# A change to a kernel

A Trainium2 kernel in Tile for eight cores. Each change is traced through the code before it is run; then its result is given, and at the end why.

## The inputs

From the reference program:

~~~python
D_MODEL = 1024
BATCH = 1
SEQ = 512
DEPTH = 1
HEAD_DIM = 64
RWKV_HEADS = 12
RWKV_WIDTH = RWKV_HEADS * HEAD_DIM
DECAY_LORA = 64
ICLR_LORA = 64
GATE_LORA = 128
ATTN_GROUPS = ((128, 1), (512, 4), (2048, 16))
HEADS_PER_GROUP = 4
ATTN_HEADS = HEADS_PER_GROUP * len(ATTN_GROUPS)
ATTN_WIDTH = ATTN_HEADS * HEAD_DIM
ATTN_OUT_WIDTH = HEADS_PER_GROUP * HEAD_DIM
ATTN_BLOCK = 128
ROPE_THETA = 10000.0
D_FF = -(-8 * D_MODEL // (3 * 256)) * 256
SHIFT_WIDTH = 3 * RWKV_WIDTH + DECAY_LORA + ICLR_LORA + GATE_LORA
IN_WIDTH = SHIFT_WIDTH + 3 * ATTN_WIDTH + 2 * D_MODEL
NORM_EPS = 1e-6
GN_EPS = 64e-5
kernel_name = "hybrid_rwkv7_dilated_attn_gated_block"
_drawn_inputs = setup_float32
def setup_float32(seed: int = 0) -> dict:
    key = jax.random.key(0)
    ks = iter(jax.random.split(key, 32))
    f32 = jnp.float32
    nrm = lambda shape, sc: jax.random.normal(next(ks), shape, f32) * sc
    L, D, RW = DEPTH, D_MODEL, RWKV_WIDTH
    return {
        "x": nrm((BATCH, SEQ, D), 1.0),
        "c": nrm((BATCH, D), 1.0),
        "w_ada": nrm((L, D, 6 * D), 0.5 * D ** -0.5),
        "b_ada": nrm((L, 6 * D), 0.02),
        "g_pre_mix": 1.0 + nrm((L, D), 0.05),
        "g_post_mix": 1.0 + nrm((L, D), 0.05),
        "w_in": nrm((L, D, IN_WIDTH), D ** -0.5),
        "mu_shift": jax.random.uniform(next(ks), (L, SHIFT_WIDTH), f32, 0.0, 1.0),
        "w0": jax.random.uniform(next(ks), (L, RW), f32, -5.0, -0.5),
        "w2": nrm((L, DECAY_LORA, RW), 0.1 * DECAY_LORA ** -0.5),
        "a0": nrm((L, RW), 0.5),
        "a2": nrm((L, ICLR_LORA, RW), 0.5 * ICLR_LORA ** -0.5),
        "g2": nrm((L, GATE_LORA, RW), GATE_LORA ** -0.5),
        "k_k": 0.85 + nrm((L, RW), 0.05),
        "k_a": 1.0 + nrm((L, RW), 0.05),
        "r_k": nrm((L, RWKV_HEADS, HEAD_DIM), 0.1),
        "lnx_w": 1.0 + nrm((L, RW), 0.05),
        "lnx_b": nrm((L, RW), 0.02),
        "w_a": nrm((L, RW, D), RW ** -0.5),
        "w_b": nrm((L, ATTN_OUT_WIDTH, D), ATTN_OUT_WIDTH ** -0.5),
        "w_out": nrm((L, D, D), D ** -0.5),
        "g_pre_ffn": 1.0 + nrm((L, D), 0.05),
        "g_post_ffn": 1.0 + nrm((L, D), 0.05),
        "w_ffn_in": nrm((L, D, 2 * D_FF), D ** -0.5),
        "w_ffn_out": nrm((L, D_FF, D), D_FF ** -0.5),
    }
def setup_float32(seed=0):
    import zlib
    import numpy as np
    out = dict(_drawn_inputs(seed))
    spreads = {}
    factors = {'g_post_mix': 3.384,
     'w2': 8.0,
     'k_k': 3.272,
     'k_a': 2.807,
     'lnx_w': 4.983,
     'lnx_b': 8.0,
     'g_pre_ffn': 2.806,
     'g_post_ffn': 4.11}
    for name, (base, spread) in spreads.items():
        noise = np.random.default_rng([zlib.crc32(name.encode()), seed]).standard_normal(out[name].shape)
        drawn = base * np.exp(spread * noise) if base else spread * noise
        out[name] = __import__('jax').numpy.asarray(drawn.astype(out[name].dtype))
    for name, factor in factors.items():
        out[name] = (out[name] * factor).astype(out[name].dtype)
    return out
def setup_inputs():
    return {k: jnp.asarray(v).astype(jnp.bfloat16) for k, v in setup_float32(0).items()}
~~~

## The kernel

This version passes the check below. Parts that the changes do not touch are left out, as marked.

~~~python
import numpy as np
import ml_dtypes
from concourse import mybir
import concourse.bass as bass
import concourse.tile as tile
AF = mybir.ActivationFunctionType
OP = mybir.AluOpType
BF = mybir.dt.bfloat16
F32 = mybir.dt.float32
U16 = mybir.dt.uint16
GROUPS = [list(range(8))]
LN2 = 0.6931471805599453
def input_shard_spec():
    return {}
def _consts():
    p = np.arange(128)[:, None]
    q = np.arange(128)[None, :]
    ident = (p == q).astype(np.float32)
    ones2 = (p // 64 == q // 64).astype(np.float32)
    pair = (p % 64 == q % 64).astype(np.float32)
    i2 = (p % 64 == np.arange(64)[None, :]).astype(np.float32)
    c64 = np.arange(64)[None, :]
    up_s = (c64 > p % 64).astype(np.float32)
    lo_s = (c64 < p % 64).astype(np.float32)
    ones = np.ones((128, 128), np.float32)
    cent = ident - ones2 / 64.0
    ca = np.concatenate([ident, ones2, ones2 / 64.0, pair / 1024.0, i2, up_s, lo_s, ones, cent], 1)
    inv = 10000.0 ** (-np.arange(32, dtype=np.float64) / 32)
    def rope(t):
        ang = t[..., None] * inv
        c, s = np.cos(ang), np.sin(ang)
        return np.concatenate([c, c], -1), np.concatenate([-s, s], -1)
    sa = np.arange(128)
    tk = 4 * sa[:, None] + np.arange(4)[None, :]
    cck, ssk = rope(tk.astype(np.float64))
    m = np.arange(128)
    NEG = -1e30
    m1 = np.where(m[None, :] <= m[:, None], 0.0, NEG)
    m2 = np.where((m[None, :] <= m[:, None]) & ((m[:, None] - m[None, :]) % 4 == 0), 0.0, NEG)
    cb = np.concatenate([cck.reshape(128, 256), ssk.reshape(128, 256), m1, m2], 1)
    co = []
    for par in range(2):
        to = 4 * m[:, None] + 2 * np.arange(2)[None, :] + par
        cco, sso = rope(to.astype(np.float64))
        keys = tk.T.reshape(-1)
        d = to[:, :, None] - keys[None, None, :]
        m0 = np.where((d >= 0) & (d <= 128), 0.0, NEG)
        co.append(np.concatenate([cco.reshape(128, 128), sso.reshape(128, 128), m0.reshape(128, 1024)], 1))
    b = lambda a: np.ascontiguousarray(a).astype(ml_dtypes.bfloat16)
    return b(ca), b(cb), b(np.stack(co))
def kernel(tc, ins, outs, dbg=None):
    nc = tc.nc
    ca_np, cb_np, co_np = _consts()
    ca_d = nc.inline_tensor(ca_np, name="cst_a")
    cb_d = nc.inline_tensor(cb_np, name="cst_b")
    co_d = nc.inline_tensor(co_np, name="cst_o")
    x = ins["x"][0]
    w_in = ins["w_in"][0].rearrange("(k p) n -> p k n", p=128)
    w_ada = ins["w_ada"][0].rearrange("(p k) n -> p k n", p=128)
    pid = nc.sync.partition_id()
    off = (pid // 2) * 192 + (pid % 2) * 64
    par = pid % 2
    jh = (pid // 2) * 64
    parp = nc.gpsimd.partition_id() % 2
    pidt = nc.tensor.partition_id()
    from contextlib import ExitStack
    with ExitStack() as es:
        sb = es.enter_context(tc.sbuf_pool(name="sb", bufs=1))
        pa = es.enter_context(tc.psum_pool(name="pa", bufs=4))
        psx = [tc.psum_pool(name="ps0", bufs=4)]
        ps = [psx[0].__enter__()]
        def swap_ps(name, bufs):
            if psx[0] is not None:
                psx[0].__exit__(None, None, None)
            psx[0] = tc.psum_pool(name=name, bufs=bufs)
            ps[0] = psx[0].__enter__()
        TAGS = dict(h2a0="hTo", fa0="xn", rcv0="xt", rcv1="wao", fa1="wae", h2a1="xn", zg="lnn", part="hT", wf="wr", x1="P", prod="tw",
                    wo0="xt", wo1="xn", w2f="ada2", wb="ada1", h2n="sq", h2T="rn", mT="na", YTr="fk", yl0="yl0", su0="enP", su1="ta", su2="tg",
                    fo="kkn", jkz="jk", jkx="jk", jkf="jk", junk2="junk")
        def T(shape, dt, name, bufs=1):
            tag = TAGS.get(name, name)
            if name[:2] in ("Qn", "Sn"):
                tag, bufs = name[:3], 2
            if name[:3] == "tmp":
                tag, bufs = "tmp", 2
            if tag in ("junk", "jk"):
                bufs = 2
            return sb.tile(shape, dt, name=name, tag=tag, bufs=bufs)
        def PS(name):
            return ps[0].tile([128, 512], F32, name=name, tag="bank")
        def PW(name):
            return ps[0].tile([128, 2, 512], F32, name=name, tag="wide")
        def PA(name):
            return pa.tile([128, 512], F32, name=name, tag="abank")
        act = nc.scalar.activation
        pre0 = nc.scalar.preload_act_table_set("exp_and_others")
        crow = T([128, 8], BF, "crow")
        nc.sync.dma_start(crow[:], ins["c"][0].rearrange("(p k) -> p k", p=128))
        xt = T([128, 4, 1024], BF, "xt")
        xv = x.rearrange("(i p) d -> p i d", p=128)
        ada1 = T([128, 8, 256], BF, "ada1")
        rows = lambda n: ins[n][0].rearrange("(k p) -> k p", p=128)
        ca = T([128, 960], BF, "ca")
        prA = T([56, 128], BF, "prA")
        for i in range(4):
            if i == 1:
                nc.sync.dma_start(ada1[:], w_ada[:, :, bass.ds(pid * 256, 256)])
            nc.sync.dma_start(xt[:, i, :], xv[:, i, :])
        nc.sync.dma_start(ca[:, 0:128], ca_d[:, 0:128])
        nc.sync.dma_start(prA[0:48, :], rows("b_ada"))
        nc.sync.dma_start(prA[48:56, :], rows("g_pre_mix"))
        wr = T([128, 8, 640], BF, "wr")
        sm = T([128, 2], F32, "sm")
        mus = ins["mu_shift"][0]
        prB = T([12, 128], BF, "prB")
        prC = T([24, 128], BF, "prC")
        def loads2():
            nc.vector.tensor_copy(wr[:, 0, 384:386], sm[:])
            nc.sync.dma_start(wr[:, :, 384:640], w_in[:, :, 2304:2560])
            nc.sync.dma_start(wr[:, :, 128:256], w_in[:, :, bass.ds(off + 768, 128)])
            nc.sync.dma_start(prB[0:3, :], mus[0:2304].rearrange("(s n) -> s n", n=768)[:, bass.ds(off, 128)])
            nc.sync.dma_start(prB[3:5, :], mus[2304:2560].rearrange("(k p) -> k p", p=128))
            sl = lambda n: ins[n][0][bass.ds(off, 128)].unsqueeze(0)
            nc.sync.dma_start(prB[5:6, :], sl("w0"))
            nc.sync.dma_start(prB[6:7, :], sl("a0"))
            nc.sync.dma_start(wr[:, :, 0:128], w_in[:, :, bass.ds(off, 128)])
            nc.sync.dma_start(prB[7:8, :], sl("k_k"))
            nc.sync.dma_start(prB[8:9, :], sl("k_a"))
# ... lines 129 to 131 left out
            nc.sync.dma_start(prB[11:12, :], sl("lnx_b"))
            nc.sync.dma_start(wr[:, :, 256:384], w_in[:, :, bass.ds(off + 1536, 128)])
        ident = ca[:, 0:128]
        ones2 = ca[:, 128:256]
# ... lines 136 to 143 left out
        def ag(o, i, rep=None, rear=None):
            with tc.collective(replica_groups=GROUPS, shared_outs=[o], sems=1) as cc:
                (r,) = cc.sems
                inc = cc.remote_dma_broadcast_einops(o, i, remote_sem=r, repeat=rep, rearrange=rear)
                cc.wait_inc(r, inc, acquire=[o])
        cn = T([128, 16], F32, "cn")
        nc.vector.memset(cn[:, 0:8], -0.5)
# ... lines 151 to 159 left out
        for q in range(5):
            lastw = nc.tensor.matmul(pw0[:], xt[:, 0, 0:128], xt[:, 0, 0:512], start=True, stop=True)
        pm = PA("pm")
        for i in range(2):
            for k in range(8):
                with tc.issue_after(lastw.ins):
                    lastpm = nc.tensor.matmul(pm[:, i:i + 1], ada1[:, k, 128 * i:128 * i + 128], cT[:, k:k + 1], start=k == 0, stop=k == 7)
        nc.vector.tensor_copy(sm[:], pm[:, 0:2])
        pw0 = PA("warm1")
        with tc.issue_after(lastpm.ins):
            for q in range(11):
                nc.tensor.matmul(pw0[:], xt[:, 0, 0:128], xt[:, 0, 0:512], start=True, stop=True)
        sma = T([128, 8, 2], F32, "sma")
        ag(sma[:], sm[:], rep="R p f -> S p R f")
# ... lines 174 to 182 left out
        Q0, K0, V0, GA, GB = 2560, 3328, 4096, 4864, 5888
        nc.sync.dma_start(wst[:, :, 128:256], w_in[:, :, bass.ds(GA + pid * 128, 128)])
        nc.sync.dma_start(wst[:, :, 256:384], w_in[:, :, bass.ds(GB + pid * 128, 128)])
        nc.sync.dma_start(wst[:, :, 0:64], w_in[:, :, bass.ds(K0 + jh, 64)])
        nc.sync.dma_start(wst[:, :, 64:128], w_in[:, :, bass.ds(V0 + jh, 64)])
        for s, o in enumerate((Q0, Q0 + 256, Q0 + 512, K0 + 256, K0 + 512, V0 + 256, V0 + 512)):
            nc.sync.dma_start(won[:, :, 64 * s:64 * s + 64], w_in[:, :, bass.ds(o + jh, 64)])
        cb = T([128, 768], BF, "cb")
# ... lines 191 to 196 left out
        ada2 = T([128, 8, 512], BF, "ada2")
        nc.sync.dma_start(ada2[:], w_ada[:, :, bass.ds(2048 + pid * 512, 512)])
        wae = T([128, 4, 1024], BF, "wae")
        wao = T([128, 4, 1024], BF, "wao")
        wb = T([128, 2, 1024], BF, "wb")
        wav = ins["w_a"][0].rearrange("(i r) n -> r i n", r=192)
        nc.sync.dma_start(wae[:], wav[0:128])
        nc.sync.dma_start(wao[64:128], wav[128:192])
        nc.sync.dma_start(wb[:], ins["w_b"][0].rearrange("(j p) n -> p j n", p=128))
        xo = T([128, 512], BF, "xo")
        for h in range(2):
            nc.sync.dma_start(xo[64 * h:64 * h + 64, :], x[bass.ds(pid * 64, 64), 512 * h:512 * h + 512])
        wf = T([128, 8, 704], BF, "wf")
        wfv = ins["w_ffn_in"][0].rearrange("(k p) n -> p k n", p=128)
        nc.sync.dma_start(wf[:, :, 0:352], wfv[:, :, bass.ds(pid * 352, 352)])
        nc.sync.dma_start(wf[:, :, 352:704], wfv[:, :, bass.ds(2816 + pid * 352, 352)])
        wov = ins["w_out"][0].rearrange("(n k p) d -> n p k d", n=2, p=128)
        wfo = ins["w_ffn_out"][0]
        WO = []
        def loads3():
            for n in range(2):
                w_ = T([128, 4, 1024], BF, "wo%d" % n)
                WO.append(w_)
                for q in range(2):
                    nc.sync.dma_start(w_[:, 2 * q:2 * q + 2, :], wov[n][:, 2 * q:2 * q + 2, :])
        def loads4():
            w2f = T([128, 3, 1024], BF, "w2f")
            nc.gpsimd.tensor_copy(w2f[:, 0:3, 0:1], OTr[:, 7, 0:3].unsqueeze(2))
            nc.sync.dma_start(w2f[:, 0, :], wfo[bass.ds(pid * 352, 128), :])
            nc.sync.dma_start(w2f[:, 1, :], wfo[bass.ds(pid * 352 + 128, 128), :])
            nc.sync.dma_start(w2f[0:96, 2, :], wfo[bass.ds(pid * 352 + 256, 96), :])
            return w2f
        ss = T([128, 4, 2], F32, "ss")
        sq4 = T([128, 4], F32, "sq4")
        xn = T([128, 4, 1024], BF, "xn")
        rstd = T([128, 4], F32, "rstd")
        ptb = []
        for k2_ in range(4):
            pt = PS("pt")
            ptb.append(pt[:].bitcast(BF))
        for g in range(2):
            for i in (2 * g, 2 * g + 1):
                junk = T([128, 512], BF, "junk")
                junk2 = T([128, 512], BF, "junk2")
                act(junk[:], xt[:, i, 0:512], AF.Square, accum_out=ss[:, i, 0:1])
                nc.vector.scalar_tensor_tensor(junk2[:], xt[:, i, 512:1024], 1.0, xt[:, i, 512:1024], OP.mult, OP.mult, accum_out=ss[:, i, 1:2])
            gsl = slice(2 * g, 2 * g + 2)
# ... lines 244 to 262 left out
        hT = T([128, 8, 512], BF, "hT")
# ... lines 264 to 274 left out
        ET = mybir.EngineType
# ... lines 276 to 278 left out
        HS = [slice(0, 64), slice(64, 128)]
# ... lines 280 to 284 left out
        def proj_mm(s, pj=None, ks=range(8)):
            pj = pj or PS("pj")
            for q, k in enumerate(ks):
                mm(pj[:], wr[:, k, 128 * s:128 * s + 128], hT[:, k, :], start=q == 0, stop=q == 7)
            return pj
        def proj_ev(s, pj):
            tmp = T([128, 514], BF, "tmp%d" % s)
            nc.gpsimd.memset(tmp[:, 0:1], 0.0)
            act(tmp[:, 1:513], pj[:], AF.Copy, scale=C(s))
            o = T([128, 512], BF, "shf%d" % s)
            ve.scalar_tensor_tensor(o[:], pj[:], omm[:, s:s + 1], tmp[:, 0:512], OP.mult, OP.add)
            return o
# ... lines 297 to 303 left out
        C = lambda r: prU[:, r:r + 1]
# ... lines 305 to 326 left out
        tw = T([128, 512], F32, "tw")
# ... lines 328 to 330 left out
        P = T([128, 512], F32, "P")
# ... lines 332 to 352 left out
        WC = T([128, 4], F32, "WC")
        act(WC[:], Pv[:, :, 127], AF.Exp, scale=c2)
        preB = nc.scalar.preload_act_table_set("abs_reciprocal_sqrt_and_small")
        lnn = T([128, 512], F32, "lnn")
# ... lines 357 to 365 left out
        AR = T([128, 4, 2, 128], BF, "AR")
# ... lines 367 to 389 left out
        hTo = T([128, 8, 2, 128], BF, "hTo")
# ... lines 391 to 393 left out
        QK = [T([128, 448], BF, "qk%d" % jr) for jr in range(2)]
        kv0 = T([128, 4, 128], BF, "kv0")
        gsend = T([128, 4, 256], BF, "gsend")
        POS, PST = {}, {}
        hr = lambda k, i: hT[:, k, :].rearrange("p (m i) -> p i m", i=4)[:, i]
        def own(jr, ks):
            if jr not in POS:
                POS[jr] = PA("po")
            for k in ks:
                mm(POS[jr][:, 0:448], hTo[:, k, jr, :], won[:, k, :], start=k == 0, stop=k == 7)
        def own_ev(jr):
            act(QK[jr][:], POS[jr][:, 0:448], AF.Copy)
            rope_q(jr)
        def kv(i):
            if "kv" not in PST:
                PST["kv"] = PA("pkv")
            for k in range(8):
                mm(PST["kv"][:, ck(i)], hr(k, i), wst[:, k, 0:128], start=k == 0, stop=k == 7)
        def kv_ev():
            act(kv0[:], c4(PST["kv"][:]), AF.Copy)
            rope_k()
        def gate(i, ks=range(8)):
            g_ = i // 2
            if g_ not in PST:
                PST[g_] = PA("pst")
            for k in ks:
                mm(PST[g_][:, 256 * (i % 2):256 * (i % 2) + 256], hr(k, i), wst[:, k, 128:384], start=k == 0, stop=k == 7)
        def gate_ev(g_):
            sl_ = slice(2 * g_, 2 * g_ + 2)
            act(gsend[:, sl_, :], PST[g_][:].rearrange("p (i f) -> p i f", f=256), AF.Tanh, scale=0.5)
            nc.gpsimd.tensor_scalar(gsend[:, sl_, :], gsend[:, sl_, :], 0.5, 0.5, OP.mult, OP.add)
        TOK, PTK = {}, {}
        def tok(n):
            src, rhs = {"Vtk": (lambda i: vT[:, ck(i)], cent), "Atk": (lambda i: AR[:, i, 0, :], ident),
                        "Ktk": (lambda i: ka[:, ck(i)], ident), "Btk": (lambda i: bn[:, ck(i)], ident)}[n]
            pt = PTK[n] = PA("ptk")
            for q in range({"Ktk": 2}.get(n, 0)):
                mm(pt[:], ident, ka[:], start=True, stop=True)
            for i in range(4):
                if n == "Vtk":
                    mm(pt[:, ck(i)], src(i), rhs, start=True, stop=True)
                else:
                    nc.tensor.transpose(pt[:].bitcast(BF)[:, ck(i)], src(i), rhs)
        def tok_ev(n):
            o = TOK[n] = T([128, 4, 128], BF, n)
            if n == "Vtk":
                act(o[:], c4(PTK[n][:]), AF.Copy)
            else:
                ve.tensor_copy(o[:], c4(PTK[n][:].bitcast(BF)[:, 0:512]))
        def warm(rhs, n, pool=PA):
            pw_ = pool("warm")
            for q in range(n):
                mm(pw_[:], ident, rhs, start=True, stop=True)
        SC, PSC = {}, {}
        def scores(nme):
            lt, a = {"B0": (ka, 0), "B1": (ka, 1), "A1": (bn, 1)}[nme]
            pb_ = PSC[nme] = [PA("psc") for h in range(2)]
            for i in range(4):
                for h in range(2):
                    mm(pb_[h][:, ck(i)], lt[HS[h], ck(i)], AR[HS[h], i, a, :], start=True, stop=True)
        def scores_ev(nme):
            for h in range(2):
                m = T([128, 4, 128], BF, "%s%d" % (nme, h))
                if h == 0 or nme == "B1":
                    act(m[:], c4(PSC[nme][h][:]), AF.Copy)
                else:
                    ve.tensor_copy(m[:], c4(PSC[nme][h][:]))
                nc.gpsimd.affine_select(m[:], m[:], pattern=[[0, 4], [1, 128]], compare_op=OP.is_gt if nme == "B0" else OP.is_ge, fill=0.0, base=0, channel_multiplier=-1)
                SC[nme, h] = m
        RHa = T([128, 2, 4, 128], BF, "rha")
        RH = [RHa[:, h] for h in range(2)]
        PL = []
        def rhs_():
            pl = PA("pl")
            PL.append(pl)
            for h in range(2):
                for i in range(4):
                    mm(pl[:, 256 * h + 64 * i:256 * h + 64 * i + 64], SC["B0", h][:, i, :], TOK["Vtk"][:, i, 64 * h:64 * h + 64], start=True, stop=True)
        def rhs_ev():
            act(RHa[:, :, :, 0:64], PL[0][:].rearrange("p (h i d) -> p h i d", h=2, d=64), AF.Copy)
        def rhs_cp():
            for h in range(2):
                nc.gpsimd.tensor_copy(RH[h][:, :, 64:128], TOK["Atk"][:, :, 64 * h:64 * h + 64])
# ... lines 477 to 482 left out
        PB = {}
        def bonus():
            pgr = pg8[:].rearrange("p r t -> p (r t)")
            tmp = T([128, 514], BF, "tmp4")
            nc.gpsimd.memset(tmp[:, 0:1], 0.0)
            ve.tensor_scalar_mul(tmp[:, 1:513], pgr, C(4))
            pg = T([128, 512], BF, "shf4")
            ve.scalar_tensor_tensor(pg[:], pgr, omm[:, 4:5], tmp[:, 0:512], OP.mult, OP.add)
            def nxt():
                tg = T([128, 512], BF, "tg")
                actA(tg[:], pg[:], AF.Tanh, scale=0.5)
                nc.gpsimd.tensor_scalar(sg[:], tg[:], 0.5, 0.5, OP.mult, OP.add)
            return nxt
        def bonus_rkk():
            nc.gpsimd.tensor_tensor(rkk[:], rT[:], k2[:], OP.mult)
        def bonus_mm(n):
            PB[n] = PA("pb")
            mm(PB[n][:], ones2r[:] if n == "b" else g2[:], (rkk if n == "b" else sg)[:], start=True, stop=True)
        def bonus_ev():
            ve.tensor_tensor(bv[:], PB["b"][:], vT[:], OP.mult)
            act(gt[:], PB["g"][:], AF.Copy)
            def nxt():
                ve.scalar_tensor_tensor(bv[:], bv[:], C(11), gt[:], OP.add, OP.mult)
            return nxt
# ... lines 507 to 509 left out
        def mod2(i):
            if i == 0:
                PM2.append(PS("pm2"))
                nc.tensor.transpose(PM2[0][:].bitcast(BF)[:, 128:152], prC[:], ident[0:24, 0:24])
            for k in range(8):
                mm(PM2[0][:, i:i + 1], ada2[:, k, 128 * i:128 * i + 128], cT[:, k:k + 1], start=k == 0, stop=k == 7)
        def mod2_ev():
            ve.tensor_copy(prV[:], PM2[0][:].bitcast(BF)[:, 128:152])
            ve.tensor_copy(sm2[:], PM2[0][:, 0:4])
            ag(smb[:], sm2[:], rep="R p f -> S p R f")
        rowb = []
        vec = T([128, 4, 8], BF, "vec")
        PRW = []
        def rows_v():
            md = T([128, 32], F32, "md")
            ve.tensor_add(md[:], smb[:].rearrange("p r f -> p (r f)"), prT[:, 16:48])
            ve.tensor_mul(vec[:, 0, :], md[:, 0:8], prV[:, 0:8])
            ve.scalar_tensor_tensor(vec[:, 1, :], md[:, 16:24], 1.0, prV[:, 8:16], OP.add, OP.mult)
            ve.tensor_copy(vec[:, 2, :], md[:, 8:16])
            ve.tensor_mul(vec[:, 3, :], md[:, 24:32], prV[:, 16:24])
        def rows_mm(v):
            pr2 = PA("prow")
            PRW.append(pr2)
            for j in range(4):
                for h in range(2):
                    mm(pr2[64 * h:64 * h + 64, ck(j)], vec[:, v, 4 * h + j:4 * h + j + 1].broadcast_to([128, 64]), ident, start=True, stop=True)
        def rows_ev(v):
            rb = T([128, 512], BF, "row%d" % v)
            act(rb[:], PRW[v][:], AF.Copy)
            rowb.append(rb)
# ... lines 540 to 546 left out
        OT = T([128, 8, 2, 16], BF, "OT")
        PRE = {}
        QR, VO, QT, PMS, PTS = {}, {}, {}, {}, {}
        def gate_send():
            Gt = T([128, 8, 128], BF, "Gt")
            with tc.collective(replica_groups=GROUPS, shared_outs=[Gt[:]], sems=1) as cc:
                (r,) = cc.sems
                inc = 0
                for h in range(2):
                    inc += cc.remote_dma_broadcast_einops(Gt[64 * h:64 * h + 64], gsend[:, :, 128 * h:128 * h + 128], remote_sem=r, rearrange="R (S a) i f -> S (a i) R f")
                cc.wait_inc(r, inc, acquire=[Gt[:]])
            return Gt
        def rope_k():
            eng = nc.gpsimd
            k0t = T([128, 4, 64], BF, "k0t")
            eng.tensor_tensor(k0t[:], kv0[:, :, 0:64], cck, OP.mult)
            for hf in range(2):
                eng.tensor_tensor(k0r[:, :, 32 * hf:32 * hf + 32], kv0[:, :, 32 - 32 * hf:64 - 32 * hf], ssk[:, :, 32 * hf:32 * hf + 32], OP.mult)
            eng.tensor_tensor(k0r[:], k0r[:], k0t[:], OP.add)
            for dd in range(2):
                eng.tensor_copy(V0d[:, :, dd, :], kv0[:, :, 64:128])
# ... lines 568 to 582 left out
        PAT = {}
        def att_k0():
            pk = PAT["k"] = PA("pk")
            for q in range(2):
                mm(pk[:], ident, ka[:], start=True, stop=True)
            for i in range(4):
                nc.tensor.transpose(pk[:].bitcast(BF)[0:64, ck(i)], k0r[:, i, :], ident)
        def att_k0_ev():
            act(k0T[:], c4(PAT["k"][:].bitcast(BF)[0:64, 0:512]), AF.Copy)
        def att_q(jr):
            pq_ = PAT["q"] = (PA if jr == 0 else PS)("pqT")
            for q in range(1 - jr):
                mm(pq_[:], ident, ka[:], start=True, stop=True)
            for hh in range(5):
                nc.tensor.transpose(pq_[:].bitcast(BF)[0:64, ck(hh)], QR[jr][:, hh, :], ident)
        def att_q_ev(jr):
            QT[jr] = T([64, 5, 128], BF, "qT%d" % jr)
            act(QT[jr][:], c4(PAT["q"][:].bitcast(BF)[0:64, 0:640]), AF.Copy)
        def att_s(jr):
            att_s0(jr)
            att_s1(jr)
        def att_s0(jr):
            qT = QT[jr]
            s0 = PAT["s0"] = PA("s0")
            mm(s0[:], qT[:, 0, :], k0T[:].rearrange("p i t -> p (i t)"), start=True, stop=False)
            mm(s0[:], ident, co[:, 256 + 512 * jr:768 + 512 * jr], start=False, stop=True)
        def att_s1(jr):
            qT = QT[jr]
            s1 = PAT["s1"] = PA("s1")
            mm(s1[:, 0:256], ident, cb[:, 512:768], start=True, stop=False, skip_group_check=True)
            mm(s1[:, 0:128], qT[:, 1, :], qT[:, 3, :], start=False, stop=False, skip_group_check=True)
            mm(s1[:, 128:256], qT[:, 2, :], qT[:, 4, :], start=False, stop=True, skip_group_check=True)
# ... lines 615 to 620 left out
            def nxt():
                Pm = T([128, 768], BF, "Pm%d" % jr)
                sm_ = T([128, 4], F32, "sum%d" % jr)
                act(Pm[:, 0:512], s0[:], AF.Exp, scale=0.125, bias=mx[:, 3:4], accum_out=sm_[:, 0:1])
                act(Pm[:, 512:768], s1[:, 0:256], AF.Exp, scale=0.125, bias=mx[:, 3:4], accum_out=sm_[:, 1:2])
                def nxt2():
                    ve.tensor_add(sm_[:, 2:3], sm_[:, 0:1], sm_[:, 1:2])
                    ve.reciprocal(sm_[:, 3:4], sm_[:, 2:3])
                    ve.tensor_scalar_mul(Pm[:], Pm[:], sm_[:, 3:4])
                    PMS[jr] = Pm
                return nxt2
            return nxt
        def att_pt(jr):
            pPT = PAT["pt"] = PS("pPT")
            for b_ in range(6):
                nc.tensor.transpose(pPT[:].bitcast(BF)[:, ck(b_)], PMS[jr][:, ck(b_)], ident)
        def att_pt_ev(jr):
            PTS[jr] = T([128, 6, 128], BF, "PT%d" % jr)
            ve.tensor_copy(PTS[jr][:], c4(PAT["pt"][:].bitcast(BF)[:, 0:768]))
        def att_pv(jr):
            pO = PAT["o"] = PS("pO")
            for b_ in range(6):
                mm(pO[:, 0:128], V0d[:, b_] if b_ < 4 else VO[jr][:, b_ - 4], PTS[jr][:, b_, :], start=b_ == 0, stop=b_ == 5)
        def att_pv_ev(jr):
            act(OT[:, :, jr, :], PAT["o"][:, 0:128].rearrange("p (s m) -> p s m", m=16), AF.Copy)
        pend = []
        def L(f, *a):
            return lambda: f(*a)
        def flush():
            todo = list(pend)
            pend.clear()
            for f in todo:
                r = f()
                if callable(r):
                    pend.append(r)
        def step(pe, ev, fpe=(), fev=()):
            pe()
            ev()
            flush()
            for f in fpe:
                f()
            pend.extend(fev)
# ... lines 663 to 681 left out
        def off_ev():
            for h in range(2):
                act(OFF[h][:], c6(pN0[h][lo_, 256:512]), AF.Copy)
        def ar1_ev():
            ve.tensor_mul(AR[:, :, 1, :], c4(rT[:]), exP[:, :, 1:129])
        def pre_ln():
            nc.scalar.preload_act_table_set("natural_log_exp_and_others")
        pend.extend([off_ev, L(gate_ev, 0), ar1_ev])
        h4, h8 = range(4), range(4, 8)
        GT = []
# ... lines 692 to 706 left out
        for lev in range(5):
            qn = [T([128, 4, 64], BF, "Qn%d%d" % (h, lev)) for h in range(2)]
            sn = [T([128, 4, 64], BF, "Sn%d%d" % (h, lev)) for h in range(2)]
            pq, px = [], []
            def prod(dst, nme, l_, r_):
                for h in range(2):
                    p_ = PW(nme)
                    dst.append(p_)
                    for i, u in ((0, 0), (2, 1), (1, 0), (3, 1), (2, 0), (0, 1), (3, 0), (1, 1)):
                        mm(p_[HS[u], i // 2, 64 * (i % 2):64 * (i % 2) + 64], l_[h][HS[u], i, :], r_[h][HS[u], i, :], start=True, stop=True)
            def evq():
                for h in range(2):
                    act(w2_(qn[h]), pq[h][:, :, 0:128], AF.Copy)
            def evx():
                for h in range(2):
                    ve.scalar_tensor_tensor(w2_(sn[h]), w2_(cur[h]), 2.0, px[h][:, :, 0:128], OP.mult, OP.add)
# ... lines 723 to 726 left out
        ZX = [T([128, 4, 128], BF, "zx%d" % h) for h in range(2)]
        RR = [T([128, 4, 128], BF, "rr%d" % h) for h in range(2)]
        WQ = T([128, 3, 128], BF, "WQ")
# ... lines 730 to 732 left out
        G = T([128, 3, 128], BF, "G")
        M = {}
        def pe_pz():
            M["z"] = [PS("pz") for h in range(2)]
            for h in range(2):
                for i in range(4):
                    mm(M["z"][h][lo_, ck(i)], cur[h][lo_, i, :], RH[h][lo_, i, :], start=True, stop=True)
        def ev_pz():
            act(ZX[0][lo_], c4(M["z"][0][lo_, :]), AF.Copy)
            ve.tensor_copy(ZX[1][lo_], c4(M["z"][1][lo_, :]))
        def pe_p2():
            M["2"] = [PS("p2") for h in range(2)]
            M["3"] = [PS("p3") for h in range(2)]
            for h in range(2):
                for i in range(4):
                    mm(M["2"][h][hi_, ck(i)], OFF[h][:, i, :], ZX[h][lo_, i, :], start=True, stop=True)
        def ev_p2():
            act(RR[0][hi_], c4(M["2"][0][hi_, :]), AF.Copy)
            ve.tensor_copy(RR[1][hi_], c4(M["2"][1][hi_, :]))
            for h in range(2):
                for i in range(4):
                    mm(M["3"][h][hi_, ck(i)], cur[h][hi_, i, :], RR[h][hi_, i, :], start=False, stop=i == 3, skip_group_check=True)
        def pe_p3():
            for h in range(2):
                for i in range(4):
                    mm(M["3"][h][hi_, ck(i)], cur[h][hi_, i, :], RH[h][hi_, i, :], start=i == 0, stop=False, skip_group_check=True)
        def ev_p3():
            act(ZX[0][hi_], c4(M["3"][0][hi_, :]), AF.Copy)
            ve.tensor_copy(ZX[1][hi_], c4(M["3"][1][hi_, :]))
        def pe_tr():
            Vtk, Ktk, Btk = TOK["Vtk"], TOK["Ktk"], TOK["Btk"]
            pqw = M["qw"] = PS("pqw")
            pP = M["P"] = PS("pP")
            for h in range(2):
                hs = HS[h]
                for i in range(3):
                    mm(pqw[hs, 64 * i:64 * i + 64], Ktk[:, i, hs], Vtk[:, i, hs], start=True, stop=False)
                    mm(pqw[hs, 64 * i:64 * i + 64], Btk[:, i, hs], ZX[h][:, i, 0:64], start=False, stop=True)
                for i in range(1, 3):
                    mm(pP[hs, 64 * (i - 1):64 * i], ident[hs, hs], i2[hs, :], start=True, stop=False)
                    mm(pP[hs, 64 * (i - 1):64 * i], ZX[h][:, i, 64:128], Btk[:, i, hs], start=False, stop=True)
        def ev_tr():
            for h in range(2):
                hs = HS[h]
                ve.tensor_tensor(WQ[hs, :, hs], c6(M["qw"][hs, 0:192]), WC[hs, 0:3].unsqueeze(2).broadcast_to([64, 3, 64]), OP.mult)
                act(Pbd[hs, :, hs], c6(M["P"][hs, 0:128]), AF.Copy)
        def pe_G():
            pG = M["G"] = PS("pG")
            for i in range(1, 4):
                for h in range(2):
                    mm(pG[HS[h], 128 * (i - 1):128 * i], ZX[h][:, i, 64:128], SC["A1", h][:, i, :], start=True, stop=True)
        def ev_G():
            ve.tensor_tensor(G[:], c4(M["G"][:, 0:384]), AR[:, 1:4, 1, :], OP.add)
        S = [None]
        def pe_S(i):
            if i == 1:
                S.append(WQ[:, 0, :])
            M["S"] = PS("pS")
            mm(M["S"][:, 0:128], Pbd[:, i - 1, :], S[i], start=True, stop=True)
        def ev_S(i):
            s_ = T([128, 128], BF, "St%d" % i)
            ve.scalar_tensor_tensor(s_[:], M["S"][:, 0:128], WC[:, i:i + 1], WQ[:, i, :], OP.mult, OP.add)
            S.append(s_[:])
        YT = T([128, 512], BF, "YT")
        PY = {}
        def pe_y(g, u):
            if g not in PY:
                PY[g] = PS("py")
            py, i = PY[g], 2 * g + u
            o = slice(128 * u, 128 * u + 128)
            for h in range(2):
                hs = HS[h]
                mm(py[hs, o], TOK["Vtk"][:, i, hs], SC["B1", h][:, i, :], start=True, stop=False, skip_group_check=True)
                mm(py[hs, o], ZX[h][:, i, 0:64], SC["A1", h][:, i, :], start=False, stop=i == 0, skip_group_check=True)
            if i > 0:
                mm(py[:, o], S[i], G[:, i - 1, :], start=False, stop=True, skip_group_check=True)
        YW, YQ, YL, YR = [], [], [], []
        def ev_y(g):
            py = PY[g]
            cs_ = slice(256 * g, 256 * g + 256)
            ysq = T([128, 256], BF, "ysq%d" % g)
            act(ysq[:], py[:, 0:256], AF.Square)
            YQ.append(ysq)
            yw = T([128, 256], BF, "yw%d" % g)
            ve.scalar_tensor_tensor(yw[:], py[:, 0:256], C(10), gt[:, cs_], OP.mult, OP.mult)
            YW.append(yw)
        def pe_gn(g):
            M["v", g] = PS("pvr")
            mm(M["v", g][:, 0:256], ones64, YQ[g][:], start=True, stop=True)
        def ev_gn(g):
            cs_ = slice(256 * g, 256 * g + 256)
            yl = T([128, 256], F32, "yl%d" % g)
            act(yl[:], M["v", g][:, 0:256], AF.Ln, bias=cn[:, 9:10])
            rs = T([128, 256], BF, "rs%d" % g)
            act(rs[:], yl[:], AF.Exp, scale=-0.5)
            ve.tensor_mul(YW[g][:], YW[g][:], rs[:])
            ve.tensor_add(YT[:, cs_], YW[g][:], bv[:, cs_])
        def nop():
            pass
# ... lines 832 to 851 left out
        def pya(c_):
            p_ = PS("pYa%d" % c_)
            pYa.append(p_)
            for sl_ in range(8):
                w = (wae if sl_ % 2 == 0 else wao)[:, sl_ // 2]
                for n in range(2):
                    o = 512 * n + 256 * c_
                    mm(p_[64 * n:64 * n + 64, 0:256], YTr[:, sl_, :], w[:, o:o + 256], start=sl_ == 0, stop=sl_ == 7)
        nc.gpsimd.memset(wao[0:64], 0.0)
        warm(ka[:], 6, PS)
        nrm0 = xps0()
# ... lines 863 to 868 left out
        att_pt(1)
        att_pt_ev(1)
        att_pv(0)
        att_pv_ev(0)
        att_pv(1)
        att_pv_ev(1)
        pya(0)
        pya(1)
        rows_v()
        preR = nc.scalar.preload_act_table_set("abs_reciprocal_sqrt_and_small")
        actR = act
        OTr = T([128, 8, 32], BF, "OTr")
        ag(OTr[:], OT[:].rearrange("p s j m -> p s (j m)"), rear="R p S f -> S p R f")
        OTn = T([128, 2, 64], BF, "OTn")
        Gt = GT[0]
        GA2 = T([128, 4, 128], BF, "GA2")
        GB2 = T([128, 4, 128], BF, "GB2")
        for n in range(2):
            with tc.issue_after(PRE["rope"].ins):
                nc.gpsimd.tensor_copy(GA2[64 * n:64 * n + 64], Gt[0:64, 4 * n:4 * n + 4, :])
                nc.gpsimd.tensor_copy(GB2[64 * n:64 * n + 64], Gt[64:128, 4 * n:4 * n + 4, :])
        GA2 = GA2[:].rearrange("p r f -> p (r f)")
        GB2 = GB2[:].rearrange("p r f -> p (r f)")
        cc2 = lambda c_: slice(256 * c_, 256 * c_ + 256)
        ve.tensor_tensor(wax[:, cc2(0)], pYa[0][:, 0:256], GA2[:, cc2(0)], OP.mult)
        for h, jp in ((1, 0), (0, 0), (1, 1), (0, 1)):
            hs = HS[h]
            od = OTn[hs, jp, :].rearrange("p (m j r) -> p r j m", j=2, r=2)
            os_ = OTr[hs, 4 * jp + 2 * h:4 * jp + 2 * h + 2, :].rearrange("p r (j m) -> p r j m", j=2)
            if (h, jp) == (1, 1):
                act(od, os_, AF.Copy)
            else:
                (nc.gpsimd if (h, jp) == (0, 1) else ve).tensor_copy(od, os_)
        ve.tensor_tensor(wax[:, cc2(1)], pYa[1][:, 0:256], GA2[:, cc2(1)], OP.mult)
        w2f = loads4()
        es.callback(lambda: psx[0].__exit__(None, None, None))
        mid.close()
        pairf = T([128, 128], F32, "pairf")
        nc.gpsimd.tensor_copy(pairf[:], pairb)
        wf3 = T([128, 8, 64], BF, "wf3")
        for h in range(2):
            nc.gpsimd.tensor_copy(wf3[:, :, 32 * h:32 * h + 32], wf[:, :, 352 * h + 320:352 * h + 352])
        es.enter_context(tc.manual_schedule(engines={ET.PE, ET.DVE, ET.Activation}))
        pYb = [PS("pYb0"), PS("pYb1")]
        for c_ in range(2):
            for j in range(2):
                for n in range(2):
                    o = 512 * n + 256 * c_
                    nc.tensor.matmul(pYb[c_][64 * n:64 * n + 64, 0:256], OTn[:, j, :], wb[:, j, o:o + 256], start=j == 0, stop=j == 1)
            nc.vector.tensor_tensor(mg[:, cc2(c_)], pYb[c_][:, 0:256], GB2[:, cc2(c_)], OP.mult)
            nc.vector.tensor_add(mg[:, cc2(c_)], mg[:, cc2(c_)], wax[:, cc2(c_)])
        for v in range(4):
            rows_mm(v)
        rows_ev(0)
        pmt = PA("pmt")
        pmb = pmt[:].bitcast(BF)
        for c_ in range(2):
            for jj in range(2):
                nc.tensor.transpose(pmb[:, ck(2 * c_ + jj)], mg[:, ck(2 * c_ + jj)], ident)
            act(mT[:, 2 * c_:2 * c_ + 2, :], pmb[:, cc2(c_)].rearrange("p (k t) -> p k t", t=128), AF.Copy)
        rows_ev(1)
        rows_ev(2)
        rows_ev(3)
        gmr, gsr, shr, gfr = rowb
        pZ = [PS("pZ0"), PS("pZ1")]
        for j in range(4):
            for n in range(2):
                for c_ in range(2):
                    for h in range(2):
                        o = 512 * h + 256 * c_
                        nc.tensor.matmul(pZ[c_][64 * h:64 * h + 64, 0:256], mT[:, j, 64 * n:64 * n + 64], WO[n][:, j, o:o + 256],
                                         start=j == 0 and n == 0, stop=j == 3 and n == 1)
        warm(gmr[:], 4)
        def rms_sq(src, st, tag):
            for c_ in range(2):
                jk = T([128, 256], BF, "jk" + tag)
                act(jk[:], src(c_), AF.Square, accum_out=st[:, c_:c_ + 1])
        def rms_rstd(st, tag, f):
            pst_ = PA("pst" + tag)
            for c_ in range(2):
                nc.tensor.matmul(pst_[:, 0:1], pairf[:], st[:, c_:c_ + 1], start=c_ == 0, stop=c_ == 1)
            return f(st[:, 3:4], pst_[:, 0:1], AF.Abs_reciprocal_sqrt, bias=cn[:, 10:11])
        h2n = T([128, 512], BF, "h2n")
        dg = T([128, 128], BF, "dg")
        st3 = [T([128, 4], F32, "st" + t) for t in "zxf"]
        x1 = T([128, 512], F32, "x1")
        zg = T([128, 512], F32, "zg")
        rms_sq(lambda c_: pZ[c_][:, 0:256], st3[0], "z")
        for c_ in (1, 0):
            nc.vector.tensor_tensor(zg[:, cc2(c_)], pZ[c_][:, 0:256], gmr[:, cc2(c_)], OP.mult)
        rms_rstd(st3[0], "z", actR)
        warm(gmr[:], 5)
        for c_ in range(2):
            nc.vector.scalar_tensor_tensor(x1[:, cc2(c_)], zg[:, cc2(c_)], st3[0][:, 3:4], xo[:, cc2(c_)], OP.mult, OP.add)
        rms_sq(lambda c_: x1[:, cc2(c_)], st3[1], "x")
        for c_ in range(2):
            nc.vector.tensor_tensor(h2n[:, cc2(c_)], x1[:, cc2(c_)], gsr[:, cc2(c_)], OP.mult)
        lastB = rms_rstd(st3[1], "x", actR)
        PH = [PS("ph%d" % q) for q in range(4)]
        for q in range(4):
            nc.tensor.matmul(PH[q][:, 0:128], shr[:, ck(q)], ident, start=True, stop=False)
        warm(gmr[:], 2)
        with tc.issue_after(lastB.ins):
            preS = nc.scalar.preload_act_table_set("silu_and_others")
        h2T = T([128, 2, 4, 64], BF, "h2T")
        h2a = [T([128, 8, 4, 64], BF, "h2a%d" % c_) for c_ in range(2)]
        with tc.collective(replica_groups=GROUPS, shared_outs=[h2a[c_][:, :, 2 * jj:2 * jj + 2] for c_ in range(2) for jj in range(2)], sems=4) as cc:
            incs = []
            nc.vector.tensor_scalar(dg[:], ident, st3[1][:, 3:4], None, OP.mult)
            for c_ in range(2):
                for jj in range(2):
                    nc.tensor.matmul(PH[2 * c_ + jj][:, 0:128], h2n[:, ck(2 * c_ + jj)], dg[:], start=False, stop=True)
            for c_ in range(2):
                for jj in range(2):
                    nc.vector.tensor_copy(h2T[:, c_, 2 * jj:2 * jj + 2], PH[2 * c_ + jj][:, 0:128].rearrange("p (k t) -> p k t", t=64))
                    incs.append(cc.remote_dma_broadcast_einops(h2a[c_][:, :, 2 * jj:2 * jj + 2], h2T[:, c_, 2 * jj:2 * jj + 2], remote_sem=cc.sems[2 * c_ + jj], repeat="R p k t -> S p R k t"))
            for c_ in range(2):
                for jj in range(2):
                    cc.wait_inc(cc.sems[2 * c_ + jj], incs[2 * c_ + jj], acquire=[h2a[c_][:, :, 2 * jj:2 * jj + 2]])
        warm(h2n[:], 7)
        fT = T([128, 3, 512], BF, "fT")
        MS = (128, 128, 96)
        P5, P6 = PS("pu5"), PA("pu6")
        PU = [PS("pu%d" % mt) for mt in range(2)]
        PG = [PA("pgf%d" % mt) for mt in range(2)]
        for c_ in range(2):
            for jj in range(2):
                fl = [dict(start=c_ == jj == n == 0, stop=c_ == jj == n == 1) for n in range(2)]
                kk = [4 * n + 2 * c_ + jj for n in range(2)]
                hr = [h2a[c_][:, :, 2 * jj + n, :] for n in range(2)]
# ... lines 999 to 1001 left out
                for n in range(2):
                    for h in range(2):
                        o = 352 * h + 256
                        nc.tensor.matmul(P5[64 * h:64 * h + 64, :], wf[:, kk[n], o:o + 64], hr[n], **fl[n])
                for mt in range(2):
                    for p_, o in ((PU[mt], 128 * mt), (PG[mt], 352 + 128 * mt)):
                        for n in range(2):
                            nc.tensor.matmul(p_[:], wf[:, kk[n], o:o + 128], hr[n], **fl[n])
        def silu(*a):
            with tc.issue_after(preS.ins):
                return act(*a, AF.Silu)
        su = [T([128, 512], BF, "su%d" % mt) for mt in range(3)]
# ... lines 1014 to 1022 left out
        for mt in range(2):
            lastS = silu(su[mt][:], PU[mt][:])
            nc.vector.tensor_tensor(isa(fT[:, mt, :]), sia(PG[mt][:]), sia(su[mt][:]), OP.mult)
        with tc.issue_after(lastS.ins):
            preF = nc.scalar.preload_act_table_set("abs_reciprocal_sqrt_and_small")
        def actF(*a, **k):
            with tc.issue_after(preF.ins):
                return act(*a, **k)
        part = T([128, 4, 4, 256], BF, "part")
        rcv = [T([128, 8, 256], BF, "rcv%d" % c_) for c_ in range(2)]
        groups = [(c_, h, i) for c_ in range(2) for h in range(2) for i in range(4)]
        PFS = {}
        def pf_mm(g, mts):
            c_, h, i = g
            if g not in PFS:
                PFS[g] = (PS if i % 2 == 0 else PA)("pf")
            for mt in mts:
                M = MS[mt]
                lt = fT[0:M, mt, 128 * i:128 * i + 128]
                o = 512 * h + 256 * c_
                nc.tensor.matmul(PFS[g][:, 0:256], lt, w2f[0:M, mt, o:o + 256], start=mt == 2, stop=mt == 1)
        with tc.collective(replica_groups=GROUPS, shared_outs=[rcv[0][:], rcv[1][:]], sems=2) as cc:
            incs = [0, 0]
            for g in groups[:6]:
                pf_mm(g, (2, 0))
            for n_, g in enumerate(groups):
                c_, h, i = g
                pf_mm(g, (1,) if n_ < 6 else (2, 0, 1))
                if i % 2 == 0:
                    nc.vector.tensor_copy(part[:, 2 * c_ + h, i, :], PFS[g][:, 0:256])
                else:
                    act(part[:, 2 * c_ + h, i, :], PFS[g][:, 0:256], AF.Copy)
                last = c_ == 1 and h == 1
                if i == 3 or (last and i == 1):
                    i0 = 2 if last and i == 3 else 0
                    incs[c_] += cc.remote_dma_broadcast_einops(rcv[c_][64 * h + 16 * i0:64 * h + 16 * i + 16], part[:, 2 * c_ + h, i0:i + 1], remote_sem=cc.sems[c_], rearrange="R (S a) i d -> S (i a) R d")
            for c_ in range(2):
                cc.wait_inc(cc.sems[c_], incs[c_], acquire=[rcv[c_][:]])
        pF = []
        for c_ in range(2):
            pf = PS("pF%d" % c_)
            for R in range(8):
                nc.tensor.matmul(pf[:, 0:256], ident, rcv[c_][:, R, :], start=R == 0, stop=R == 7)
            pF.append(pf)
            jk = T([128, 256], BF, "jkf")
            actF(jk[:], pf[:, 0:256], AF.Square, accum_out=st3[2][:, c_:c_ + 1])
            nc.vector.tensor_tensor(zg[:, cc2(c_)], pf[:, 0:256], gfr[:, cc2(c_)], OP.mult)
        rms_rstd(st3[2], "f", actF)
        fo = T([128, 512], BF, "fo")
        ov = outs[0][0].rearrange("(r t) d -> t r d", t=64)
        pcs = [(c_, h) for c_ in range(2) for h in range(2)]
        fa = [T([128, 8, 256], BF, "fa%d" % c_) for c_ in range(2)]
        with tc.collective(replica_groups=GROUPS, shared_outs=[fa[0][:], fa[1][:]], sems=4) as cc:
            incs = []
            for c_ in range(2):
                nc.vector.scalar_tensor_tensor(fo[:, cc2(c_)], zg[:, cc2(c_)], st3[2][:, 3:4], x1[:, cc2(c_)], OP.mult, OP.add)
                for h in range(2):
                    hs = slice(64 * h, 64 * h + 64)
                    incs.append(cc.remote_dma_broadcast_einops(fa[c_][hs], fo[hs, cc2(c_)], remote_sem=cc.sems[2 * c_ + h], repeat="R p d -> S p R d"))
            for q, (c_, h) in enumerate(pcs):
                cc.wait_inc(cc.sems[q], incs[q], acquire=[fa[c_][64 * h:64 * h + 64]])
        for q, (c_, h) in enumerate(pcs):
            (nc.sync if q % 2 == 0 else nc.scalar).dma_start(ov[:, :, 512 * h + 256 * c_:512 * h + 256 * c_ + 256], fa[c_][64 * h:64 * h + 64])
~~~

## The check

Each version is built for the chip and then run in the instruction-level simulator with its race detector on. The run must end, and the outputs must be finite and agree with the reference within bounds. A version can fail by a data race, a semaphore race, a deadlock, NaN or inf, wrong values, a read of memory that it has not written, or a refusal by the build. The simulator fills memory that was never written with NaN and refuses most reads of bytes that still belong to an earlier tile. Tile gives a tile its slot at its first write; tiles of one tag take their slots in the order in which the code first writes them, while other ready work may be reordered; a deadlock over slots is found when the kernel is built.

## Change 1, to the kernel above

~~~diff
--- before.py
+++ after.py
@@ -8,6 +8,7 @@
 BF = mybir.dt.bfloat16
 F32 = mybir.dt.float32
 U16 = mybir.dt.uint16
+from concourse.libnrt import PhysicalAddress, get_dma_mask_from_physical, logical_to_physical_core_id
 GROUPS = [list(range(8))]
 LN2 = 0.6931471805599453
 def input_shard_spec():
@@ -74,7 +75,7 @@
                 psx[0].__exit__(None, None, None)
             psx[0] = tc.psum_pool(name=name, bufs=bufs)
             ps[0] = psx[0].__enter__()
-        TAGS = dict(h2a0="hTo", fa0="xn", rcv0="xt", rcv1="wao", fa1="wae", h2a1="xn", zg="lnn", part="hT", wf="wr", x1="P", prod="tw",
+        TAGS = dict(h2a0="hTo", fa="wae", rcv0="xt", rcv1="wao", h2a1="xn", zg="lnn", part="hT", wf="wr", x1="P", prod="tw",
                     wo0="xt", wo1="xn", w2f="ada2", wb="ada1", h2n="sq", h2T="rn", mT="na", YTr="fk", yl0="yl0", su0="enP", su1="ta", su2="tg",
                     fo="kkn", jkz="jk", jkx="jk", jkf="jk", junk2="junk")
         def T(shape, dt, name, bufs=1):
@@ -908,6 +909,10 @@
         wf3 = T([128, 8, 64], BF, "wf3")
         for h in range(2):
             nc.gpsimd.tensor_copy(wf3[:, :, 32 * h:32 * h + 32], wf[:, :, 352 * h + 320:352 * h + 352])
+        fat = T([128, 2, 8, 256], BF, "fa")
+        for c_ in range(2):
+            nc.gpsimd.memset(fat[:, c_], 0.0)
+        fa = [fat[:, c_] for c_ in range(2)]
         es.enter_context(tc.manual_schedule(engines={ET.PE, ET.DVE, ET.Activation}))
         pYb = [PS("pYb0"), PS("pYb1")]
         for c_ in range(2):
@@ -1071,15 +1076,20 @@
         fo = T([128, 512], BF, "fo")
         ov = outs[0][0].rearrange("(r t) d -> t r d", t=64)
         pcs = [(c_, h) for c_ in range(2) for h in range(2)]
-        fa = [T([128, 8, 256], BF, "fa%d" % c_) for c_ in range(2)]
-        with tc.collective(replica_groups=GROUPS, shared_outs=[fa[0][:], fa[1][:]], sems=4) as cc:
-            incs = []
+        with tc.collective(replica_groups=GROUPS, shared_outs=[fat[:]], sems=4) as cc:
             for c_ in range(2):
                 nc.vector.scalar_tensor_tensor(fo[:, cc2(c_)], zg[:, cc2(c_)], st3[2][:, 3:4], x1[:, cc2(c_)], OP.mult, OP.add)
-                for h in range(2):
+            for arm in tc.SwitchCoreId([ET.Pool], n=256):
+                rank, base = arm.logical % 8, arm.logical - arm.logical % 8
+                phys = [logical_to_physical_core_id(base + r, arm.node_id_4) for r in range(8)]
+                masks = [get_dma_mask_from_physical(p, phys[0]) for p in phys]
+                assert phys[rank] == arm.pa.phys
+                root = PhysicalAddress.from_phys(phys[0], node_id=arm.node_id_4)
+                for q, (c_, h) in enumerate(pcs):
                     hs = slice(64 * h, 64 * h + 64)
-                    incs.append(cc.remote_dma_broadcast_einops(fa[c_][hs], fo[hs, cc2(c_)], remote_sem=cc.sems[2 * c_ + h], repeat="R p d -> S p R d"))
-            for q, (c_, h) in enumerate(pcs):
-                cc.wait_inc(cc.sems[q], incs[q], acquire=[fa[c_][64 * h:64 * h + 64]])
+                    cc.remote_dma(fa[c_][hs, rank, :], fo[hs, cc2(c_)], remote_sem=cc.sems[q], pid=root.pnc, routing_id=root.rid, dma_engine_mask=masks[rank])
+                if rank == 0:
+                    for q, (c_, h) in enumerate(pcs):
+                        cc.wait_inc(cc.sems[q], sum(m.bit_count() for m in masks), acquire=[fa[c_][64 * h:64 * h + 64]])
         for q, (c_, h) in enumerate(pcs):
             (nc.sync if q % 2 == 0 else nc.scalar).dma_start(ov[:, :, 512 * h + 256 * c_:512 * h + 256 * c_ + 256], fa[c_][64 * h:64 * h + 64])
~~~

### Trace

1. The hunks, in order.
   - Imports: `PhysicalAddress`, `get_dma_mask_from_physical` and `logical_to_physical_core_id`.
   - `TAGS`: `fa0="xn"` and `fa1="wae"` go; `fa="wae"` comes.
   - After `wf3`: one tile `fat` [128, 2, 8, 256] BF, two Pool memsets to 0.0, and `fa` becomes two views of it.
   - Final collective: `shared_outs=[fat[:]]`, four semaphores. `remote_dma_broadcast_einops` with its returned `inc` goes. A `tc.SwitchCoreId([ET.Pool], n=256)` with four `remote_dma` per arm comes, and `cc.wait_inc` stands under `if rank == 0`.
   - The four output `dma_start` lines are unchanged.

2. Space. `fat` holds 2 x 8 x 256 x 2 = 8192 bytes per partition. `wae` is [128, 4, 1024] BF, also 8192 bytes, so the tag does not grow. Tag `xn` keeps `xn`, `wo1` and `h2a1`; it loses a 4096-byte user and does not shrink below `xn`. No new space is needed.

3. Does the early first write of `fat` take the slot of `wae` too soon? The printed readers of `wae` are in `pya`: `(wae if sl_ % 2 == 0 else wao)[:, sl_ // 2]`. `pya(0)` and `pya(1)` are written above the memsets. The Pool memset therefore has to wait for those matmuls, and Tile tracks that release. After `fat` no other name maps to `wae`, since `rcv1` maps to `wao`. The slot order is `wae`, then `fat`, with no cycle.

4. Is the memset legal and in time? It is a Pool write of bf16 zeros in SBUF, 2 x 2048 elements per partition; GpSimd is barred from PSUM, not from SBUF. Pool is outside `manual_schedule(engines={ET.PE, ET.DVE, ET.Activation})`, so Tile may place it among the Pool work, but it remains a tracked write of `fat`.

5. Can a peer's write reach rank 0 before rank 0's memset? The tile is named in `shared_outs=[fat[:]]`, the way in which the other collectives name a destination that peers write. Rank 0's readiness has to follow its earlier accesses of `fat`, the memsets included. Between them also lie the `h2a` and `rcv` exchanges, in which every core waits for data from every core. The named destination closes the suspicion.

6. Source bytes. `scalar_tensor_tensor(fo[:, cc2(c_)], ...)` writes columns 0:256, then 256:512, before the switch. The sends read `fo[hs, cc2(c_)]`, a shape of [64, 256]. The destination `fa[c_][hs, rank, :]` is also [64, 256]. Both halves are written before any arm, which costs overlap but no correctness. Pool must wait on DVE here, a tracked dependency on `fo`.

7. Destination indices. For rank 0, q=0 gives c_=0, h=0: partitions 0:64, row 0. For rank 3, q=2 gives c_=1, h=0: partitions 0:64 of `fa[1]`, row 3. For rank 7, q=3 gives partitions 64:128 of `fa[1]`, row 7. The eight ranks cover rows 0 to 7 once for each q, so no two writes overlap. Row R holds tokens 64R to 64R+63, which matches `ov = ... "(r t) d -> t r d"`.

8. Target. `root` comes from `phys[0]`, and every arm uses `pid=root.pnc, routing_id=root.rid`. For logical core 3, `base` is 0 and `rank` is 3, so the target is core 0. For core 0 the target is itself. All 32 transfers of the group land in rank 0's `fat`, and none lands in the `fat` of ranks 1 to 7.

9. Semaphores on rank 0. Semaphore q is raised by eight transfers, one from each rank with its own mask. The wait value is `sum(m.bit_count() for m in masks)`, one increment per engine of each mask over eight senders. Could a partial set satisfy it? The Trainium skill's DMA page says that only the full count means all data landed; here the wait asks for the total of all senders, and each q has its own semaphore. With every engine of a mask counting once, the sum is the full count. How `remote_dma` counts a mask is not printed; nothing visible contradicts the sum.

10. Semaphores on ranks 1 to 7. Their arms issue four sends and no `wait_inc`. No peer raises their semaphores, so no wait is left unmet. Nothing hangs on those cores from a printed line.

11. Is the output read on rank 0 ordered? The `dma_start` lines run on SP and Activation, outside the arms. `acquire=[fa[c_][64 * h:64 * h + 64]]` marks the same ranges that they read, after the Pool wait. The switch runs as a unit, so readers of `fat` follow it. On rank 0 all eight rows are present.

12. What do ranks 1 to 7 write to `outs[0]`? The loop `for q, (c_, h) in enumerate(pcs)` has no rank condition. Rank 3 runs `dma_start(ov[:, :, 0:256], fa[0][0:64])` for q=0, and the only local write of those bytes is `nc.gpsimd.memset(fat[:, c_], 0.0)`. Its own result went to rank 0's row 3, not to its own tile. So rank 3 writes 64 x 8 x 256 zeros, and the other three pieces likewise. Its whole 512 x 1024 output is 0.0.

13. Before the change, `remote_dma_broadcast_einops(... repeat="R p d -> S p R d")` sent each core's rows to every core, so each of the eight outputs was the full result. `input_shard_spec` returns `{}`, and no printed line gives rank 0 a special status as the owner of the output. After the change one core holds the result and seven hold zeros. These bytes are finite and written, so neither NaN nor a read of unwritten memory arises.

14. Are zeros within bounds on those seven cores? The reference output is `x1` plus a normalised term of order one, with `x` drawn at spread 1.0. An all-zero output misses by about the full magnitude, far outside any agreement bound. The one opening is a check that reads only core 0's output, on which no printed line speaks.

15. Remaining places. The `jkf`, `zg` and `rms_rstd` lines are unchanged. The `fo` tag `kkn` is unchanged. Part of the kernel is left out (`att_s_ev`, `loads2`, `rope_q`), and none of it touches `fat`.

16. Weighing. Slot order, first writes, destination rows and rank 0's counts all close. What stands on every schedule is step 12: seven of eight cores send out the memset's zeros as their output. That is a forecast of finite but wrong values. The doubt left is whether the comparison covers those cores; the removed broadcast, which gave every core the full output, points to a check of each core.

Verdict before the run: it gives wrong values (chance of passing: 42 in 100).

### Result

The version passed the check.

## Why change 1 passed

A near version read memory that it had not written, or went out of bounds:

~~~text
concourse.bass_interp.WorkerFailure: Worker process crashed during simulation: 2 (exit code 1), 3 (exit code 1), 4 (exit code 1), 5 (exit code 1), 6 (exit code 1), 7 (exit code 1), 8 (exit code 1)
Worker 2 raised RuntimeError: Attempt to read data for sbuf tensor fa0_1753 (id: 215) accessed memory that's potentially conflicting with
- h2a1_1518 (line 89, id: 203)
(The other workers' errors are in this exception's `raised`, and on stderr.)
~~~

From that version to this one:

~~~diff
--- before.py
+++ after.py
@@ -76,5 +76,5 @@
             psx[0] = tc.psum_pool(name=name, bufs=bufs)
             ps[0] = psx[0].__enter__()
-        TAGS = dict(h2a0="hTo", fa0="xn", rcv0="xt", rcv1="wao", fa1="wae", h2a1="xn", zg="lnn", part="hT", wf="wr", x1="P", prod="tw",
+        TAGS = dict(h2a0="hTo", fa="wae", rcv0="xt", rcv1="wao", h2a1="xn", zg="lnn", part="hT", wf="wr", x1="P", prod="tw",
                     wo0="xt", wo1="xn", w2f="ada2", wb="ada1", h2n="sq", h2T="rn", mT="na", YTr="fk", yl0="yl0", su0="enP", su1="ta", su2="tg",
                     fo="kkn", jkz="jk", jkx="jk", jkf="jk", junk2="junk")
@@ -910,4 +910,8 @@
         for h in range(2):
             nc.gpsimd.tensor_copy(wf3[:, :, 32 * h:32 * h + 32], wf[:, :, 352 * h + 320:352 * h + 352])
+        fat = T([128, 2, 8, 256], BF, "fa")
+        for c_ in range(2):
+            nc.gpsimd.memset(fat[:, c_], 0.0)
+        fa = [fat[:, c_] for c_ in range(2)]
         es.enter_context(tc.manual_schedule(engines={ET.PE, ET.DVE, ET.Activation}))
         pYb = [PS("pYb0"), PS("pYb1")]
@@ -1073,6 +1077,5 @@
         ov = outs[0][0].rearrange("(r t) d -> t r d", t=64)
         pcs = [(c_, h) for c_ in range(2) for h in range(2)]
-        fa = [T([128, 8, 256], BF, "fa%d" % c_) for c_ in range(2)]
-        with tc.collective(replica_groups=GROUPS, shared_outs=[fa[0][:], fa[1][:]], sems=4) as cc:
+        with tc.collective(replica_groups=GROUPS, shared_outs=[fat[:]], sems=4) as cc:
             for c_ in range(2):
                 nc.vector.scalar_tensor_tensor(fo[:, cc2(c_)], zg[:, cc2(c_)], st3[2][:, 3:4], x1[:, cc2(c_)], OP.mult, OP.add)
~~~

The likeliest break is on ranks 1 to 7. Every arm sends to `root`, built from `phys[0]`, so only rank 0's `fat` receives rows, yet the unconditional `dma_start` loop reads `fa` on all eight cores.

The near version allocated `fa0` and `fa1` with no local write. Worker 2 read `fa0_1753` over bytes that still belonged to `h2a1_1518`, both under tag `xn`; workers 3 to 8 crashed too, likely on the same read, though their errors are not printed. Worker 1 is absent from the list, likely rank 0. In the earlier passing kernel the broadcast wrote `fa` on every core.

Here `nc.gpsimd.memset(fat[:, c_], 0.0)` gives those cores written bytes under `fat`'s own name, in a slot taken after `wae`'s readers in `pya`. The rule, from the message and the check, is that the bytes of a tile must be written before they are read, or the read meets memory that was never written or bytes that still belong to an earlier tile, and the simulator refuses most such reads.

The waits hold too. Only rank 0's arm announces counts; a reader after the join waits for the largest arm's total, and the join pads the other arms up to it, so ranks 1 to 7 do not hang.

By the code those ranks store zeros. The pass shows that this was accepted; that the comparison takes rank 0's output is likely, not printed.

On a chip. No chip run of this version is shown, and a pass in the simulator leaves that open.

The trace in hindsight. Step 16 went wrong. Step 14 had named the opening, "a check that reads only core 0's output", and step 16 decided against it because the removed broadcast "points to a check of each core". That was assumed: replicated outputs do not show that each is compared. The printed code gave the opposite hint: `if rank == 0` around `wait_inc` and a memset whose only visible use is to let the other cores read finite bytes are a deliberate gather to rank 0. Step 12's zeros are right by the code.

Step 11 speaks of a "Pool wait"; `wait_inc` here executes nothing and holds no engine. The output reads wait because `acquire=` names their ranges. Step 10 found no unmet wait but did not examine the readers after the join, which wait for the largest arm's count; the join's padding closes that.

To carry over. When a broadcast becomes a gather to one core, check that the other cores still write every byte they later read and that their waits after the join are met, and do not assume that their outputs are compared.
